# A change to a kernel

A Trainium2 kernel in raw Bass. Each change is traced through the code before it is run; then its result is given, and at the end why.

## The inputs

From the reference program:

~~~python
D_MODEL = 2048
BATCH = 1
SEQ = 256
DEPTH = 1
DEC_BATCH = 8
DEC_SEQ = 1
PAST_LEN = 2048
PAGE_SIZE = 128
MIX_WIDTH = D_MODEL
GLA_WIDTH = MIX_WIDTH // 2
RWKV_WIDTH = MIX_WIDTH - GLA_WIDTH
GLA_HEADS = 4
GLA_DV = GLA_WIDTH // GLA_HEADS
GLA_DK = GLA_DV // 2
GLA_KEY_WIDTH = GLA_HEADS * GLA_DK
GLA_GATE_RANK = 16
GLA_GATE_NORMALIZER = 16.0
GLA_CHUNK = 64
RWKV_HEAD = 64
RWKV_HEADS = RWKV_WIDTH // RWKV_HEAD
RWKV_W_RANK = 64
RWKV_A_RANK = 64
RWKV_G_RANK = 128
GLA_SPLITS = (GLA_KEY_WIDTH, GLA_KEY_WIDTH, GLA_WIDTH, GLA_GATE_RANK, GLA_WIDTH)
RWKV_SPLITS = (RWKV_WIDTH, RWKV_W_RANK, RWKV_WIDTH, RWKV_WIDTH, RWKV_A_RANK, RWKV_G_RANK)
GLA_COLS = sum(GLA_SPLITS)
RWKV_COLS = sum(RWKV_SPLITS)
IN_COLS = GLA_COLS + RWKV_COLS
N_GROUPS = 4
EXPERTS_PER_GROUP = 8
TOP_K_IN_GROUP = 2
EXPERT_FF = 512
NORM_EPS = 1e-6
GLA_NORM_EPS = 1e-5
RWKV_GN_EPS = 64e-5
kernel_name = 'hymba_gla_rwkv7_hmoe_adaln'
~~~

The reference program's inputs, by name, type and shape:

~~~text
x_prompt: float32 [1, 256, 2048]
x_sample: float32 [8, 1, 2048]
state_gla: float32 [1, 8, 4, 128, 256]
state_rwkv: float32 [1, 8, 16, 64, 64]
state_shift: float32 [1, 8, 3328]
c_prompt: float32 [1, 2048]
c_sample: float32 [8, 2048]
w_ada: float32 [1, 2048, 12288]
b_ada: float32 [1, 12288]
norm_mix: float32 [1, 2048]
norm_ffn: float32 [1, 2048]
w_in: float32 [1, 2048, 6416]
gla_gate_w2: float32 [1, 16, 512]
gla_gate_b: float32 [1, 512]
gla_norm: float32 [1, 256]
rwkv_mu: float32 [1, 3328]
rwkv_w0: float32 [1, 1024]
rwkv_w2: float32 [1, 64, 1024]
rwkv_a0: float32 [1, 1024]
rwkv_a2: float32 [1, 64, 1024]
rwkv_g2: float32 [1, 128, 1024]
rwkv_k_k: float32 [1, 1024]
rwkv_k_a: float32 [1, 1024]
rwkv_r_k: float32 [1, 16, 64]
rwkv_gn_w: float32 [1, 1024]
rwkv_gn_b: float32 [1, 1024]
w_out: float32 [1, 2048, 2048]
w_router_group: float32 [1, 2048, 4]
w_router_expert: float32 [1, 2048, 32]
w_exp_gate: float32 [1, 4, 8, 2048, 512]
w_exp_up: float32 [1, 4, 8, 2048, 512]
w_exp_down: float32 [1, 4, 8, 512, 2048]
norm_final: float32 [2048]
w_ada_final: float32 [2048, 4096]
b_ada_final: float32 [4096]
~~~

## The kernel

This version passes the check below. Parts that the changes do not touch are left out, as marked.

~~~python
from contextlib import ExitStack
import numpy as np
import concourse.bass as bass
from concourse import mybir
F32 = mybir.dt.float32
F32R = mybir.dt.float32r
I32 = mybir.dt.int32
ALU = mybir.AluOpType
ACT = mybir.ActivationFunctionType
AX = mybir.AxisListType
P = 128
D = 2048
KD = D // P
NP_ = 256
NS = 8
NT = NP_ + NS
TC = NP_ // P
COND = 1 + NS
CPAD = 32
BANK = 512
# ... lines 21 to 28 left out
NG, NE, FF = 4, 8, 512
NEXP = NG * NE
SLOT = 64
CAP = SLOT - NS
PASSES = -(-NP_ // CAP)
RING = 4096
MIX_SLOTS, MOE_SLOTS = 4, 6
STEPS = 6
NPAIRS = NEXP // 2
# ... lines 38 to 44 left out
M_SH1, M_SC1, M_GT1, M_SH2, M_SC2, M_GT2, M_SHF, M_SCF = range(8)
def hymba_layer(nc, x_prompt, x_sample, state_gla, state_rwkv, state_shift, c_prompt, c_sample,
# ... lines 47 to 52 left out
    with ctx:
        sems = {}
        def S(name):
            if name not in sems:
                sems[name] = ctx.enter_context(nc.semaphore(name))
            return sems[name]
# ... lines 59 to 71 left out
        def once(name):
            for sem, steps in ONCE.items():
                if name in steps.split():
                    return S(sem), steps.split().index(name) + 1
            raise KeyError(name)
        def sb(name, cols, rows=P, dt=F32):
            return ctx.enter_context(nc.sbuf_tensor(name, [rows, cols], dt))
        sizes = (("ring", (MOE_SLOTS - 1) * RING + KD * NT), ("ht", KD * NT), ("g2", 1024), ("pj", NTILE * NT))
        with ExitStack() as parts:
            ring_r, ht_r, g2_r, pj_r = (parts.enter_context(nc.sbuf_tensor(f"{name}_parts", [P, cols], F32R))
                                  for name, cols in sizes)
        ring, ht_flat, g2, pj_flat = (sb(name, cols) for name, cols in sizes)
        ta = ring[:, MIX_SLOTS * RING:MOE_SLOTS * RING]
        tb = ring[:, 2 * RING:MIX_SLOTS * RING]
        xt_flat = sb("xt", KD * NT)
        xt = xt_flat[:].rearrange("p (k n) -> p k n", n=NT)
        ht = ht_flat[:].rearrange("p (k n) -> p k n", n=NT)
        pj = pj_flat[:].rearrange("p (k n) -> p k n", n=NT)
        mod = sb("mod", 8 * KD * COND)[:].rearrange("p (s k n) -> p s k n", s=8, n=COND)
        vecs = sb("vecs", V_END)
        ident = sb("ident", P)
# ... lines 93 to 111 left out
        pb = [ctx.enter_context(nc.psum_tensor(f"pb{i}", [P, BANK], F32)) for i in range(8)]
# ... lines 113 to 185 left out
        at = [0]
        def room(cols):
            at[0] += cols
            return pj_flat[:, at[0] - cols:at[0]]
        lg_t = room(NT)[0:NG + NEXP]
        lg = room(3 * 36).rearrange("p (c n) -> p c n", n=36)
        comb = room(3 * 34).rearrange("p (c e) -> p c e", e=NEXP + 2)
        slots = room(TC * 34).rearrange("p (c e) -> p c e", e=NEXP + 2)
        wide = room(3 * NEXP).rearrange("p (c g e) -> p c g e", g=NG, e=NE)
        pick, le, oh_1, oh_2 = (room(3 * NE).rearrange("p (c e) -> p c e", e=NE) for _ in range(4))
        g_exp, oh_g = (room(3 * NG).rearrange("p (c g) -> p c g", g=NG) for _ in range(2))
        top_g, top_1, top_2, least, e2, w_1, w_2 = (room(3) for _ in range(7))
        most_f, most = room(1), room(1).bitcast(I32)
        h_tok = room(TC * D).rearrange("p (c k r) -> p c k r", c=TC, r=P)
# ... lines 200 to 217 stand in the diff
        own_w = comb[:, TC, :]
        eight = misc[:, 384:392]
        acc_s = misc[:, 392:520].rearrange("p (k n) -> p k n", n=NS)
        ms_tok = misc[:, 520:523]
        root_in = misc[:, 523:524]
        ms_all, rs_own = misc[:, 520:532], misc[:, 524:532]
        sh_rows, shs_rows = ht_flat[:, 0:D], ht_flat[:, D:D + P]
# ... lines 225 to 232 left out
        def slot(s):
            return ring[:, s * RING:(s + 1) * RING]
# ... lines 235 to 243 left out
        IN_DEST = [*range(24), TWA, TG7, *range(TK7, TK7 + 8), *range(TR, TR + 8), *range(TV7, TV7 + 8)]
# ... lines 245 to 260 left out
        block = ctx.enter_context(nc.Block())
# ... lines 262 to 264 left out
            def __call__(self, ins):
                self.n += 1
                ins.then_inc(self.sem, 1)
                self.eng.wait_ge(self.sem, self.n)
# ... lines 269 to 279 stand in the diff
        GS_BANKS = (2, 3, 4, 5)
        X_BANKS = (4, 5)
        EARLY = 2 * KD
        EARLY_AT = (TR * NT, TV7 * NT, TK7 * NT)
        EARLY_PER_TILE = (0, 1, 2, 1, 2, 1, 2, 1, 2, 2, 2, 1, 2, 2, 1, 2, 2, 1, 2, 2, 1)
        GROUPS = [slice(c * CH, (c + 1) * CH) for c in range(NCH)] + [slice(NP_, NT)]
# ... lines 286 to 292 left out
        def y_end(b):
            if b < 8:
                cols = slice((b // 2) * BANK, (b // 2 + 1) * BANK)
                return y_tok[:, b % 2, cols], sh_rows[:, cols], b % 2
            return ys_all, shs_rows, TC
        def own(x):
            return x.rearrange("p k (q s) -> p k q s", q=2)[:, :, :, NS:SLOT]
        PIECES = 8
        R2_SLOTS = (1, 2, 0)
        OUT_SLOTS = (0, 1, 2, 3)
        LEVELS = 8
        @block.sync
        def _(sp):
            def ada_load(sec):
                src = ada_src(sec)
                for i in range(8):
                    rnd, s = 2 * sec + i // 4, i % 4
                    if rnd > 0:
                        sp.wait_ge(S("ring_free"), MIX_SLOTS * (rnd - 1) + s + 1)
# ... lines 312 to 326 left out
            def in_unit(u):
# ... lines 328 to 331 left out
                else:
                    first, col = ((13, 1088), (17, 0), (21, 2112))[(u - 13) // 4]
# ... lines 334 to 351 left out
            def ada_load2(weights, sec, at, peeled=0, pieces=range(PIECES)):
                for i in pieces:
# ... lines 354 to 359 left out
                    src = weights[:, bass.ds(at * D, D)].rearrange("(k p) c -> p k c", p=P)
# ... lines 361 to 364 left out
            for tile, part, col, width in SHIFT_PARTS:
                at = tile * P + part
                sp.dma_start(ss_prompt[0, :, col:col + width], shift_out[0:1, at:at + width]).then_inc(S("ss_out"), 16)
# ... lines 368 to 373 left out
            def out_load(i):
                s = out_slot(i)
                if i >= 4:
                    sp.wait_ge(S("out_ps"), 2 * (i - 4) + 2)
# ... lines 378 to 383 left out
                sp.dma_start(slot(s).rearrange("p (k c) -> p k c", c=256),
                             w_out[0, :, i * 256:(i + 1) * 256].rearrange("(k p) c -> p k c", p=P))\
                    .then_inc(S(f"ring_full{s}"), 16)
            for i in range(8):
                out_load(i)
# ... lines 389 to 410 stand in the diff
                expert_load(0, step, step - 2)
            with sp.Fori(1, NPAIRS) as i:
                for step in range(STEPS):
                    expert_load(i, step, i * STEPS + (step - 2))
            sp.wait_ge(*once("cap_ready"))
            count = sp.value_load(most[0:1, 0:1], min_val=0, max_val=NP_)
            with sp.If(count > CAP):
                with sp.Fori(1, PASSES) as ps:
# ... lines 419 to 421 left out
            for b in (0, 1, 2, 3, 4, 5, 6, 7):
                if b in END_DVE:
                    sp.wait_ge(S("yo_d"), END_DVE.index(b) + 1)
                else:
                    sp.wait_ge(S("yo_p"), END_ACT.index(b) + 1)
                cols = slice((b // 2) * BANK, (b // 2 + 1) * BANK)
                sp.dma_start(y_prompt[0, (b % 2) * P:(b % 2 + 1) * P, cols], y_tok[:, b % 2, cols]).then_inc(S("y_out"), 16)
# ... lines 429 to 433 left out
        def _(pool):
# ... lines 435 to 452 left out
            for tile, part, col, width in SHIFT_PARTS:
                at = tile * P + part
                pool.dma_start(shift_row[:, at:at + width], state_shift[0, :, col:col + width])\
                    .then_inc(S("shift_in"), 16)
            pool.dma_start(gl_w, w_in[0, :, D:D + GATE_RANK].rearrange("(k p) c -> p k c", p=P)).then_inc(S("shift_in"), 16)
# ... lines 458 to 503 left out
            for first, last in ((0, 7), (7, 14), (14, 16)):
                at = (pj_flat[:, TWA * NT:TWA * NT + 252], pj_flat[:, TGL * NT:TGL * NT + 252], rstd[:, 0:72])[first // 7]
                at = at.rearrange("p (k c) -> p k c", c=NG + NEXP)
# ... lines 507 to 525 left out
            STEPS = 20
# ... lines 527 to 600 left out
        def _(act):
# ... lines 602 to 612 left out
            for g, group in enumerate(rows):
                at = 0
# ... lines 615 to 649 left out
            def upper(q):
                for k in range(4 * q, 4 * q + 4):
                    act.activation(ht[:, k, 0:NP_], ht[:, k, 0:NP_], ACT.Identity, bias=mod[:, M_SH1, k, 0:1],
                                   scale=gscale[:, k, 0:1]).then_inc(S("h_act"), 1)
# ... lines 654 to 661 left out
            def evac(t):
                act.wait_ge(S("in_ps"), t + 1)
                src, d = pb[t % 2][:, 0:NT], IN_DEST[t]
# ... lines 665 to 789 left out
            def rate_out(first, n):
                for i in range(first, first + n):
                    t = i % 8
                    act.wait_ge(S("rs_ps"), i + 1)
                    dst, at = ((t0, V_W0), (rb, V_A0))[i // 8]
# ... lines 795 to 877 left out
            for c in range(NCH):
# ... lines 879 to 906 left out
                for hf in range(2):
                    act.wait_ge(S("ck_sa"), c * 2 + (hf + 1))
                    act.copy(sa[:, 4 * hf:4 * hf + 4, :], eight(P_BANKS[hf])[:, 0:4, :]).then_inc(S("ck_sae"), 1)
                act.wait_ge(S("ck_y"), c * 2 + 2)
                act.copy(y8[:, :, c * CH:(c + 1) * CH], eight(3)).then_inc(S("ck_yev"), 1)
            act.wait_ge(*once("sr_ps"))
            act.copy(sr_new, eight(0)).then_inc(once("sr_evac")[0], 1)
            def out_weight_hi(t):
                s, m = out_slot(t // 2), t % 2
                act.wait_ge(S(f"ring_full{s}"), out_loads(t // 2))
                if t >= 2:
                    act.wait_ge(S("out_ps"), t - 1)
                act.copy(w_hi[:, m], weight_tile(ring, s, m)).then_inc(S("w_hi"), 1)
            def x_out(k):
                act.wait_ge(S("xT_ps"), KD + k + 1)
                act.copy(xt[:, k, 0:NP_], pb[X_BANKS[k % 2]][:, 0:NP_]).then_inc(S("xT_evac"), 1)
# ... lines 923 to 935 left out
            def mid_parts(k):
# ... lines 937 to 940 left out
                act.activation(sq_mid[k % 2], xt[:, k, :], ACT.Square).then_inc(S("sq_mid"), 1)
# ... lines 942 to 963 left out
            act.copy(lg_t, pb[6][0:NG + NEXP, 0:NT]).then_inc(once("lg_evac")[0], 1)
            mid_out(KD - 1)
            def tokens_out(c):
                act.wait_ge(*once("rs_mid"))
                act.wait_ge(S("h2t_evac"), KD)
                act.activation(h_tok[:, c], h_tok[:, c], ACT.Identity, scale=ms_tok[:, c:c + 1]).then_inc(S("h_norm"), 1)
# ... lines 970 to 975 left out
            def sh_out(b):
                act.wait_ge(S("sh_ps"), b + 1)
                if b < 4:
                    act.copy(sh_rows[:, b * BANK:(b + 1) * BANK], pb[3 + b % 4][:]).then_inc(S("sh_evac"), 1)
                else:
# ... lines 981 to 1021 stand in the diff
                with act.Fori(1, PASSES) as ps:
                    moe_act(ps)
            act.activation(root_in, root_in, ACT.Sqrt)
            for k in range(KD):
                act.wait_ge(S("m_done"), k + 1)
                act.activation(sq_end[:, k, 0:NP_], xt[:, k, 0:NP_], ACT.Square).then_inc(S("sq_end"), 1)
                act.activation(u_end[:, k, 0:NP_], xt[:, k, 0:NP_], ACT.Identity, scale=gscale[:, k, 0:1])\
                    .then_inc(S("u_act"), 1)
            act.wait_ge(*once("x2_s"))
            act.activation(sq_end[:, :, NP_:NT], xt[:, :, NP_:NT], ACT.Square).then_inc(once("sq_s")[0], 1)
# ... lines 1032 to 1043 left out
        def _(dve):
# ... lines 1045 to 1066 left out
            def rms_start(n):
                dve.wait_ge(S("ms_ps"), n)
                dve.tensor_scalar(rstd, pb[0][:, 0:NT], 1.0 / D, EPS, ALU.mult, ALU.add).then_inc(S("ms_sum"), 1)
# ... lines 1070 to 1082 left out
            def ada(sec):
                n = sec
                dve.wait_ge(S("ada_tr"), n + 1)
                src = pb[6][:].rearrange("p (j g r) -> p g j r", j=4, g=4)[:, :, :, 0:COND]
# ... lines 1087 to 1116 left out
            def evac(t):
                src, d = pb[t % 2], IN_DEST[t]
# ... lines 1119 to 1185 left out
            def level_select(l):
                dve.wait_ge(S("lv_ps"), l + 1)
                src = [pb[2 + 2 * (l % 2) + i][:].rearrange("p (h n) -> p h n", n=P) for i in range(2)]
# ... lines 1189 to 1252 left out
            for a in range(2):
                first = CPAD - NS + 4 * a
# ... lines 1255 to 1488 left out
            for i in range(2):
                ks = slice(8 + 4 * i, 12 + 4 * i)
                dve.wait_ge(S("o_hi"), i + 2)
                dve.tensor_tensor(ht_lo[:, ks, :], ht[:, ks, :], ht_hi[:, ks, :].bitcast(F32), ALU.subtract)\
                    .then_inc(S("out_lo"), 1)
            dve.wait_ge(S("consts"), N_CONSTS + N_MASKS + 1 + N_STATE + 5)
# ... lines 1495 to 1503 stand in the diff
                dve.tensor_tensor(weight_tile(ring_r, s, m), weight_tile(ring, s, m), w_hi[:, m].bitcast(F32),
                                  ALU.subtract).then_inc(S("w_lo_d"), 1)
            for t in range(KD):
                dve.wait_ge(S("out_ps"), t + 1)
                dve.wait_ge(S("xT_evac"), KD + t + 1)
                b = pb[t % 4]
                dve.scalar_tensor_tensor(out=xt[:, t, 0:NP_], in0=b[:, 0:NP_], scalar=mod[:, M_GT1, t, 0:1],
                                         in1=xt[:, t, 0:NP_], op0=ALU.mult, op1=ALU.add)
                dve.wait_ge(S("x1"), t)
                link(dve.tensor_tensor(tmp_s, b[:, NP_:NT], mod[:, M_GT1, t, 1:COND], ALU.mult))
                dve.tensor_tensor(xt[:, t, NP_:NT], xt[:, t, NP_:NT], tmp_s, ALU.add).then_inc(S("x1"), 1)
# ... lines 1515 to 1549 left out
            dve.tensor_tensor(e2, top_2, top_1, ALU.subtract).then_inc(once("rt_d2")[0], 1)
# ... lines 1551 to 1562 left out
            dve.tensor_tensor(wide, oh_1.unsqueeze(2).to_broadcast([P, 3, NG, NE]), by_g, ALU.mult).then_inc(once("routed")[0], 1)
# ... lines 1564 to 1573 left out
            dve.tensor_copy(most[:, 0:1], most_f).then_inc(once("cap_ready")[0], 1)
            link(dve.scalar_tensor_tensor(out=sl, in0=pb[1][:, 0:2 * NEXP].rearrange("p (c e) -> p c e", e=NEXP),
                                          scalar=float(NS + 1), in1=wide.rearrange("p c g e -> p c (g e)")[:, 0:TC],
                                          op0=ALU.add, op1=ALU.mult))
            link(dve.tensor_scalar(sl, sl, -1.0, None, ALU.add))
# ... lines 1579 to 1599 stand in the diff
                    dve.memset(own_w, 0.0).then_inc(S("m_next"), 1)
                    dve.wait_ge(S("m_next"), ps)
                    dve.wait_ge(S("m_ga"), ps * GA)
                moe_dispatch(ps * 17, 0)
                if isinstance(ps, int):
                    dve.tensor_copy(shs_in.rearrange("p (b k) -> p k b", k=KD), mod[:, M_SHF, :, 1:COND])\
# ... lines 1606 to 1635 stand in the diff
                with dve.Fori(1, PASSES) as ps:
                    moe_dve(ps)
            for k in range(KD):
                dve.wait_ge(S("m_last"), k + 1)
                out = pb[LAST_BANKS[k % 3]]
                dve.tensor_tensor(acc_s[:, k, :], acc_s[:, k, :], out[:, NP_:NT], ALU.add)
                dve.scalar_tensor_tensor(out=xt[:, k, 0:NP_], in0=out[:, 0:NP_], scalar=mod[:, M_GT2, k, 0:1],
                                         in1=xt[:, k, 0:NP_], op0=ALU.mult, op1=ALU.add).then_inc(S("m_done"), 1)
# ... lines 1644 to 1652 left out
            dve.tensor_tensor(xt[:, :, NP_:NT], xt[:, :, NP_:NT], acc_s, ALU.add).then_inc(once("x2_s")[0], 1)
# ... lines 1654 to 1667 left out
            dve.tensor_scalar(ms_tok[:, TC:3], pb[7][:, TC:3], 1.0 / D, EPS, ALU.mult, ALU.add).then_inc(once("rss_sum")[0], 1)
# ... lines 1669 to 1673 left out
            dve.wait_ge(S("sh_evac"), 5)
# ... lines 1675 to 1683 left out
        def _(pe):
# ... lines 1685 to 1729 left out
            def x_turn(q):
                for k in range(4 * q, 4 * q + 4):
                    if k >= 4:
                        pe.wait_ge(S("xT_evac"), k - 3)
                    bank = pb[2 + k % 4]
# ... lines 1735 to 1793 left out
            def level(l):
# ... lines 1795 to 1799 left out
                for i in range(1 if l == 0 else 2):
                    for h in range(GLA_H):
                        ks, qs = (0, 1) if l == 0 else (i, i)
# ... lines 1803 to 1834 left out
            def sample_out(j):
                h, a = j // 2, j % 2
                pe.wait_ge(S("gs_s"), j + 1)
                for g in range(4):
                    at = NP_ + 4 * a + g
# ... lines 1840 to 2264 left out
            def mid_turn(k):
# ... lines 2266 to 2269 left out
                pe.transpose(pb[7][0:NS, NP_:NP_ + P], u_mid[k % 2][:, NP_:NT], ident[:]).then_inc(S("h2t_ps"), 1)
# ... lines 2271 to 2280 left out
            for t in range(KD):
# ... lines 2282 to 2294 left out
                out_tile(t, 8 if t < 2 or t == KD - 1 else 0).then_inc(S("out_ps"), 1)
# ... lines 2296 to 2307 left out
            def sh_turn(b):
                if b >= 4:
                    pe.wait_ge(S("sh_evac"), b - 3)
                    last = pe.transpose(pb[3 + b % 4][:, 0:P], shs_in, ident[:])
                else:
                    for j in range(4):
                        last = pe.matmul(pb[3 + b % 4][:, j * P:(j + 1) * P],
                                         mod[:, M_SHF, 4 * b + j, 0:1].to_broadcast([P, P]), ident[:], start=True, stop=True)
                last.then_inc(S("sh_ps"), 1)
# ... lines 2317 to 2324 left out
            for b in range(2, 4):
                sh_turn(b)
            pe.wait_ge(*once("routed"))
            m = [wide[:, c].rearrange("p g e -> p (g e)") for c in range(TC)]
            pe.matmul(pb[1][:, 0:NEXP], mstrict[:], m[0], start=True, stop=True)
            pe.matmul(pb[1][:, NEXP:2 * NEXP], ones[:], m[0], start=True, stop=False)
            pe.matmul(pb[1][:, NEXP:2 * NEXP], mstrict[:], m[1], start=False, stop=True)
# ... lines 2332 to 2437 stand in the diff
                return last
            def last_quad(j):
                pe.wait_ge(S("sq_quad"), 3 * j + 3)
# ... lines 2441 to 2444 left out
            def last_turn(b):
# ... lines 2446 to 2450 left out
                if b >= 6:
                    before = b - 6
                    if before in END_DVE:
                        pe.wait_ge(S("yo_d"), END_DVE.index(before) + 1)
                    else:
                        pe.wait_ge(S("yo_a"), END_ACT.index(before) + 1)
                if c == TC:
                    last = pe.transpose(pb[END_BANKS[b % 6]][:, 0:P], us_all, ident[:])
                else:
                    for j in range(4):
                        last = pe.transpose(pb[END_BANKS[b % 6]][:, j * P:(j + 1) * P], u_end[:, 4 * q + j, c * P:(c + 1) * P], ident[:])
                last.then_inc(S("yo_ps"), 1)
            for k in range(KD):
                last_scatter(k)
# ... lines 2465 to 2471 stand in the diff
            last_quad(2)
            for k in range(12, KD):
                last = last_squares(k)
# ... lines 2475 to 2499 left out
    for name, shape in _OUTS:
# ... lines 2501 to 2505 left out
~~~

## The check

Each version is built for the chip and then run in the instruction-level simulator with its race detector on. The run must end, and the outputs must be finite and agree with the reference within bounds. A version can fail by a data race, a semaphore race, a deadlock, NaN or inf, wrong values, a read of memory that it has not written, or a refusal by the build. The simulator fills memory that was never written with NaN and refuses most reads of bytes that still belong to an earlier tile.

## Change 1, to the kernel above

~~~diff
--- before.py
+++ after.py
@@ -200,18 +200,19 @@
         xg = room(KD * P).rearrange("p (k s) -> p k s", s=P)
         sg_at = at[0]
         sg = room(FF)
-        sg_in_rows = sg.rearrange("p (r c) -> p c r", c=FF // P)
-        hid_t = room(FF).rearrange("p (c s) -> p c s", s=P)
-        disp = room(TC * P).rearrange("p (c s) -> p c s", c=TC)
-        w_slot = room(1)
-        y_hi, y_lo = (pj_r[:, at[0] + i * D:at[0] + (i + 1) * D] for i in range(2))
+        sg2 = sg.rearrange("p (e f) -> p e f", e=2)
+        sg_in_rows = sg.rearrange("p (e r c) -> p e c r", e=2, c=FF // P)
+        hid_t = room(FF).rearrange("p (e c s) -> p e c s", e=2, s=SLOT)
+        disp = room(TC * 2 * P).rearrange("p (c e a s) -> p c e a s", c=TC, e=2, a=2)
+        w_slot = room(2)
+        y_hi, y_lo = (pj_r[:, at[0] + i * D:at[0] + (i + 1) * D].rearrange("p (e n f) -> p e n f", e=2, n=2) for i in range(2))
         hs_tok = xg.rearrange("p k s -> p (k s)")[0:NS].rearrange("p (k r) -> p k r", r=P)
         mid_at = pj_flat[:, sg_at:sg_at + 5 * NT]
         u_mid = [mid_at[:, i * NT:(i + 1) * NT] for i in range(2)]
         sq_mid = [mid_at[:, (2 + i) * NT:(3 + i) * NT] for i in range(2)]
         sq_acc = mid_at[:, 4 * NT:5 * NT]
         assert at[0] + 2 * D <= NTILE * NT
-        pwt = g2_r[:, 0:NT]
+        pwt = g2_r[:, 0:2 * NT].rearrange("p (e n) -> p e n", e=2)
         h2s = misc[:, 0:KD * NS].rearrange("p (k n) -> p k n", n=NS)
         slot_no = misc[:, 128:256].rearrange("p (a s) -> p a s", a=2)
         own_slot = misc[0:NS, 256:384]
@@ -269,11 +270,19 @@
         def levels(flat, size):
             v = flat.rearrange("p (b n) -> p b n", n=size)
             return v, v[:, :, size // 2 - 1:size // 2].to_broadcast([P, GLA_H * NP_ // size, size])
-        GA, XG = 4 * NPAIRS + 2, 2 * NPAIRS + 1
+        GA, XG = 4 * NPAIRS + 4, 2 * NPAIRS + 2
         counts = {}
-        def moe_slot(step, q):
-            return (2, 0, 4)[step % 3] + q
+        STEP_GATE = (0, 2)
+        STEP_UP = (1, 4)
+        STEP_DOWN = (3, 5)
+        def wide_slot(step):
+            return ring[:, step % 3 * 2 * RING:(step % 3 + 1) * 2 * RING]
         GATHER_BANKS = (7, 0, 1, 7)
+        FIRST_BANKS = (7, 2, 4, 6)
+        SCATTER_GROUPS = [(8 * n + j, 8 * n + 4 + j, 8 * n + j + 1, 8 * n + 5 + j) for n in range(2) for j in (0, 2)]
+        def y_block(y, k, e):
+            r = slice(SLOT * (k // 4 % 2), SLOT * (k // 4 % 2) + SLOT)
+            return r, y[r, e, k // 8, k % 4 * P:(k % 4 + 1) * P]
         MS_BANKS = (4, 5, 0, 1)
         LAST_BANKS = (0, 1, 2)
         GO_BANKS = (3, 4, 5, 2)
@@ -389,22 +398,17 @@
             sp.wait_ge(*once("sr_ps"))
             sp.wait_ge(S("ck_s"), 2 * NCH)
             def expert_load(pair, step, freed=None):
-                for q in range(2):
-                    s = moe_slot(step, q)
-                    if freed is not None:
-                        sp.wait_ge(S("m_step"), freed)
-                    elif s < MIX_SLOTS:
-                        sp.wait_ge(S("out_ps"), 8 + 2 * OUT_SLOTS.index(s) + 2)
-                    else:
-                        sp.wait_ge(S("out_ps"), KD)
-                    half, w = step % 2, (w_exp_gate, w_exp_up, w_exp_down)[step // 2]
-                    src = w[0].rearrange("g e a b -> (g e) a b")[bass.ds(pair * 2 + q, 1)]
-                    if step < 4:
-                        src = src.rearrange("o (p k) f -> p (o k) f", p=P)[:, 8 * half:8 * half + 8, :]
-                    else:
-                        src = src.rearrange("o (p k) f -> p (o k) f", p=P)[:, 2 * half:2 * half + 2, :]
-                    sp.dma_start(slot(s).rearrange("p (k f) -> p k f", f=src.shape[2]), src)\
-                        .then_inc(S(f"m_full{s}"), 16)
+                if freed is not None:
+                    sp.wait_ge(S("m_step"), freed)
+                elif step == 0:
+                    sp.wait_ge(S("out_ps"), 12)
+                else:
+                    sp.wait_ge(S("out_ps"), KD)
+                w, e = [(w, e) for w, steps in ((w_exp_gate, STEP_GATE), (w_exp_up, STEP_UP), (w_exp_down, STEP_DOWN))
+                        for e, at in enumerate(steps) if at == step][0]
+                src = w[0].rearrange("g e a b -> (g e) a b")[bass.ds(pair * 2 + e, 1)].rearrange("o (p k) f -> p (o k) f", p=P)
+                sp.dma_start(wide_slot(step).rearrange("p (k f) -> p k f", f=src.shape[2]), src)\
+                    .then_inc(S(f"m_full{step % 3}"), 16)
             for step in range(3):
                 expert_load(0, step)
             for step in range(3, STEPS):
@@ -981,41 +985,52 @@
                     act.copy(shs_rows, pb[3 + b % 4][:, 0:P]).then_inc(S("sh_evac"), 1)
             for b in range(4):
                 sh_out(b)
-            def moe_gather_out(ga, b):
+            def moe_gather_out(ga, b, bank):
                 act.wait_ge(S("m_ga"), ga + (b + 1))
                 for j in range(4):
                     k = 4 * b + j
                     last = act.activation(own(xg[:, k:k + 1, :]),
-                                          own(pb[GATHER_BANKS[b]][:, j * P:(j + 1) * P].rearrange("p (k s) -> p k s", s=P)),
+                                          own(pb[bank][:, j * P:(j + 1) * P].rearrange("p (k s) -> p k s", s=P)),
                                           ACT.Identity, bias=shx[:, k, 0:1])
                 last.then_inc(S("m_xga"), 1)
+            def moe_pair(t, ga):
+                def gate_out(e):
+                    act.wait_ge(S("m_step"), t * STEPS + STEP_GATE[e] + 1)
+                    act.activation(sg2[:, e], pb[0][:, e * 256:(e + 1) * 256], ACT.Silu).then_inc(S("m_sg"), 1)
+                def hidden_out(e):
+                    act.wait_ge(S("m_hp"), t * 2 + e + 1)
+                    act.copy(hid_t[:, e], pb[6][:, e * 256:(e + 1) * 256].rearrange("p (c s) -> p c s", s=SLOT))\
+                        .then_inc(S("m_ht"), 1)
+                def down_out(e):
+                    for n in range(2):
+                        if n == 0:
+                            act.wait_ge(S("m_yb"), t * 2 + e + 1)
+                        else:
+                            act.wait_ge(S("m_step"), t * STEPS + STEP_DOWN[e] + 1)
+                        act.copy(y_hi[:, e, n, :], pb[2 + 2 * e + n][:]).then_inc(S("m_yh"), 1)
+                gate_out(0)
+                act.wait_ge(S("m_wt"), t + 1)
+                act.copy(pwt[:, :, 0:NP_], pb[7][:].rearrange("p (e n) -> p e n", e=2)).then_inc(S("m_wte"), 1)
+                hidden_out(0)
+                gate_out(1)
+                down_out(0)
+                moe_gather_out(ga + 4, 0, GATHER_BANKS[0])
+                hidden_out(1)
+                moe_gather_out(ga + 4, 2, GATHER_BANKS[2])
+                down_out(1)
             def moe_act(ps):
-                moe_gather_out(ps * GA, 0)
+                moe_gather_out(ps * GA, 0, FIRST_BANKS[0])
+                moe_gather_out(ps * GA, 2, FIRST_BANKS[2])
                 if isinstance(ps, int):
                     sh_out(4)
-                    act.activation(y_hi, xt[:, 0:8, 0:NP_], ACT.Copy, scale=0.0)
-                    for n in range(4):
-                        act.activation(y_lo[:, n * BANK:(n + 1) * BANK], xt[:, 0:2, 0:NP_], ACT.Copy, scale=0.0)\
-                            .then_inc(S("m_yl"), 1)
-                if isinstance(ps, int):
                     act.wait_ge(*once("cap_ready"))
                     counts["act"] = act.value_load(most[0:1, 0:1], min_val=0, max_val=NP_)
-                with act.Fori(0, NPAIRS) as i:
-                    t = ps * NPAIRS + i
-                    moe_gather_out(ps * GA + i * 4, 2)
-                    act.wait_ge(S("m_step"), t * STEPS + 2)
-                    act.activation(sg, pb[0][:], ACT.Silu).then_inc(S("m_sg"), 1)
-                    act.wait_ge(S("m_wt"), t + 1)
-                    act.copy(pwt[:, 0:NP_], pb[7][:, 0:NP_]).then_inc(S("m_wte"), 1)
-                    moe_gather_out(ps * GA + i * 4 + 4, 0)
-                    act.wait_ge(S("m_hp"), t + 1)
-                    act.copy(hid_t, pb[6][:].rearrange("p (c s) -> p c s", s=P)).then_inc(S("m_ht"), 1)
-                    for n in range(4):
-                        if n < 3:
-                            act.wait_ge(S("m_yb"), t * 3 + n + 1)
-                        else:
-                            act.wait_ge(S("m_step"), t * STEPS + 6)
-                        act.copy(y_hi[:, n * BANK:(n + 1) * BANK], pb[2 + n][:]).then_inc(S("m_yh"), 1)
+                    moe_pair(0, 0)
+                    with act.Fori(1, NPAIRS) as i:
+                        moe_pair(i, i * 4)
+                else:
+                    with act.Fori(0, NPAIRS) as i:
+                        moe_pair(ps * NPAIRS + i, ps * GA + i * 4)
             moe_act(0)
             count = counts["act"]
             with act.If(count > CAP):
@@ -1495,9 +1510,9 @@
             dve.memset(lg, 0.0)
             dve.memset(slots, -1.0)
             dve.memset(comb, 0.0)
-            for c in range(TC):
-                dve.tensor_scalar(pwt[:, c * P:(c + 1) * P], ident[:], 0.0, None, ALU.mult)
-            link(dve.tensor_tensor(pwt[:, NP_:NT], ident[:, 0:NS], ident[:, SLOT:SLOT + NS], ALU.add))
+            for e in range(2):
+                last = dve.tensor_tensor(pwt[:, e, NP_:NT], ident[:, 0:NS], ident[:, SLOT:SLOT + NS], ALU.add)
+            link(last)
             def out_weight_lo(t):
                 dve.wait_ge(S("w_hi"), IN_TILES + t + 1)
                 s, m = out_slot(t // 2), t % 2
@@ -1579,21 +1594,46 @@
             def moe_dispatch(n, t):
                 for q in range(2):
                     for c in range(TC):
-                        last = dve.tensor_scalar(disp[:, c, q * SLOT:(q + 1) * SLOT], slot_no[:, 0, :],
+                        last = dve.tensor_scalar(disp[:, c, q], slot_no,
                                                  slots[:, c, bass.ds(t * 2 + q, 1)], None, ALU.is_equal)
                 last.then_inc(S("m_dp"), 1)
-            def moe_gather_out(ga, b):
+            def moe_gather_out(ga, b, bank):
                 dve.wait_ge(S("m_ga"), ga + (b + 1))
-                dve.tensor_tensor(own(xg[:, 4 * b:4 * b + 4, :]), own(pb[GATHER_BANKS[b]][:].rearrange("p (k s) -> p k s", s=P)),
+                dve.tensor_tensor(own(xg[:, 4 * b:4 * b + 4, :]), own(pb[bank][:].rearrange("p (k s) -> p k s", s=P)),
                                   shx[:, 4 * b:4 * b + 4, 0:1].unsqueeze(3).to_broadcast([P, 4, 2, CAP]), ALU.add)\
                     .then_inc(S("m_xgd"), 1)
             def moe_add(t):
-                for k in range(KD):
-                    dve.wait_ge(S("m_sc"), t * KD + (k + 1))
-                    out = pb[2 + k % 4]
-                    dve.tensor_tensor(acc_s[:, k, :], acc_s[:, k, :], out[:, NP_:NT], ALU.add)
-                    dve.scalar_tensor_tensor(out=xt[:, k, 0:NP_], in0=out[:, 0:NP_], scalar=mod[:, M_GT2, k, 0:1],
-                                             in1=xt[:, k, 0:NP_], op0=ALU.mult, op1=ALU.add).then_inc(S("m_add"), 1)
+                for g, ks in enumerate(SCATTER_GROUPS):
+                    for i, k in enumerate(ks):
+                        dve.wait_ge(S("m_sc"), (t - 1) * NE + (2 * g + i // 2 + 1))
+                        out = pb[2 + i]
+                        dve.tensor_tensor(acc_s[:, k, :], acc_s[:, k, :], out[:, NP_:NT], ALU.add)
+                        dve.scalar_tensor_tensor(out=xt[:, k, 0:NP_], in0=out[:, 0:NP_], scalar=mod[:, M_GT2, k, 0:1],
+                                                 in1=xt[:, k, 0:NP_], op0=ALU.mult, op1=ALU.add).then_inc(S("m_add"), 1)
+            def moe_pair(t, i, n, ga, first=False):
+                def hidden(e):
+                    dve.wait_ge(S("m_sg"), t * 2 + e + 1)
+                    dve.wait_ge(S("m_step"), t * STEPS + STEP_UP[e] + 1)
+                    dve.scalar_tensor_tensor(out=sg2[:, e], in0=sg2[:, e], scalar=w_slot[:, e:e + 1],
+                                             in1=pb[1][:, e * 256:(e + 1) * 256], op0=ALU.mult, op1=ALU.mult)\
+                        .then_inc(S("m_hid"), 1)
+                def down_lo(e):
+                    for b in range(2):
+                        dve.wait_ge(S("m_yh"), t * 4 + 2 * e + b + 1)
+                        dve.tensor_tensor(y_lo[:, e, b, :], pb[2 + 2 * e + b][:], y_hi[:, e, b, :].bitcast(F32), ALU.subtract)\
+                            .then_inc(S("m_yl"), 1)
+                if not first:
+                    moe_add(t)
+                dve.wait_ge(S("m_wt"), t + 1)
+                dve.tensor_copy(w_slot, pb[6][:, 0:2]).then_inc(S("m_ws"), 1)
+                moe_dispatch(n + 1, i + 1)
+                dve.wait_ge(S("m_ws"), t + 1)
+                hidden(0)
+                down_lo(0)
+                hidden(1)
+                moe_gather_out(ga + 4, 1, GATHER_BANKS[1])
+                moe_gather_out(ga + 4, 3, GATHER_BANKS[3])
+                down_lo(1)
             def moe_dve(ps):
                 if not isinstance(ps, int):
                     dve.tensor_scalar(sl, sl, -float(CAP), None, ALU.add)
@@ -1606,30 +1646,16 @@
                         .then_inc(once("shs_in_ready")[0], 1)
                     dve.scalar_tensor_tensor(out=gscale[:, :, :], in0=mod[:, M_SCF], scalar=1.0, in1=vec(V_NFIN, KD, COND),
                                              op0=ALU.add, op1=ALU.mult)
-                moe_gather_out(ps * GA, 1)
+                moe_gather_out(ps * GA, 1, FIRST_BANKS[1])
+                moe_gather_out(ps * GA, 3, FIRST_BANKS[3])
                 if isinstance(ps, int):
                     counts["dve"] = dve.value_load(most[0:1, 0:1], min_val=0, max_val=NP_)
-                with dve.Fori(0, NPAIRS) as i:
-                    t = ps * NPAIRS + i
-                    moe_gather_out(ps * GA + i * 4, 3)
-                    moe_add(t)
-                    dve.wait_ge(S("m_wt"), t + 1)
-                    for q in range(2):
-                        r = slice(SLOT * q, SLOT * q + SLOT)
-                        last = dve.tensor_copy(w_slot[r, :], pb[6][r, q:q + 1])
-                    last.then_inc(S("m_ws"), 1)
-                    moe_dispatch(ps * 17 + i + 1, i + 1)
-                    dve.wait_ge(S("m_ws"), t + 1)
-                    dve.wait_ge(S("m_sg"), t + 1)
-                    dve.wait_ge(S("m_step"), t * STEPS + 4)
-                    dve.scalar_tensor_tensor(out=sg, in0=sg, scalar=w_slot, in1=pb[1][:], op0=ALU.mult, op1=ALU.mult)\
-                        .then_inc(S("m_hid"), 1)
-                    moe_gather_out(ps * GA + i * 4 + 4, 1)
-                    for n in range(4):
-                        dve.wait_ge(S("m_yh"), t * 4 + n + 1)
-                        cols = slice(n * BANK, (n + 1) * BANK)
-                        dve.tensor_tensor(y_lo[:, cols], pb[2 + n][:], y_hi[:, cols].bitcast(F32), ALU.subtract)\
-                            .then_inc(S("m_yl"), 1)
+                    moe_pair(0, 0, 0, 0, first=True)
+                    with dve.Fori(1, NPAIRS) as i:
+                        moe_pair(i, i, i, i * 4)
+                else:
+                    with dve.Fori(0, NPAIRS) as i:
+                        moe_pair(ps * NPAIRS + i, i, ps * 17 + i, ps * GA + i * 4)
             moe_dve(0)
             count = counts["dve"]
             with dve.If(count > CAP):
@@ -2332,106 +2358,163 @@
             pe.matmul(pb[1][:, 2 * NEXP:3 * NEXP], ones[:], m[0], start=True, stop=False)
             pe.matmul(pb[1][:, 2 * NEXP:3 * NEXP], ones[:], m[1], start=False, stop=True).then_inc(once("rk_ps")[0], 1)
             pe.wait_ge(*once("cap_ready"))
-            def moe_gather(b):
-                bank = pb[GATHER_BANKS[b]]
+            def moe_gather(b, bank):
                 for j in range(4):
                     for c in range(TC):
-                        last = pe.matmul(bank[:, j * P:(j + 1) * P], h_tok[:, c, 4 * b + j, :], disp[:, c, :],
+                        last = pe.matmul(pb[bank][:, j * P:(j + 1) * P], h_tok[:, c, 4 * b + j, :], disp[:, c, :, 0, :],
                                          start=(c == 0), stop=(c == TC - 1))
                 last.then_inc(S("m_ga"), 1)
-            def scatter_tile(k):
-                out = pb[2 + k % 4][:, 0:NT]
-                pe.matmul(out, y_lo[:, k * P:(k + 1) * P], pwt, start=True, stop=False)
-                return pe.matmul(out, y_hi[:, k * P:(k + 1) * P], pwt, start=False, stop=True)
-            def moe_scatter(t, ks):
-                for k in ks:
-                    if k >= 4:
-                        pe.wait_ge(S("m_add"), t * KD + (k - 3))
-                    scatter_tile(k).then_inc(S("m_sc"), 1)
-            def moe_step(t, step):
-                for q in range(2):
-                    s = moe_slot(step, q)
-                    pe.wait_ge(S(f"m_full{s}"), (t * 2 + step // 3 + 1) * 16)
-                if step < 4:
-                    w = [slot(moe_slot(step, q)).rearrange("p (k f) -> p k f", f=FF) for q in range(2)]
-                    for j in range(8):
-                        k = step % 2 * 8 + j
-                        for q in range(2):
-                            last = pe.matmul(pb[step // 2][SLOT * q:SLOT * q + SLOT, :], xg[:, k, SLOT * q:SLOT * q + SLOT],
-                                             w[q][:, j, :], start=(k == 0), stop=(k == KD - 1))
+            def moe_scatter(t, g):
+                ks = SCATTER_GROUPS[g]
+                for a in range(2):
+                    for n, (e, y) in enumerate([(e, y) for e in range(2) for y in (y_lo, y_hi)]):
+                        for i in (2 * a, 2 * a + 1):
+                            r, block = y_block(y, ks[i], e)
+                            last = pe.matmul(pb[2 + i][:, 0:NT], block, pwt[r, e, :], start=(n == 0), stop=(n == 3))
+                    last.then_inc(S("m_sc"), 1)
+            def moe_full(t, step):
+                pe.wait_ge(S(f"m_full{step % 3}"), (t * 2 + step // 3 + 1) * 16)
+            def moe_in(step, e, bank, k0, k1):
+                w = wide_slot(step).rearrange("p (k f) -> p k f", f=FF)
+                for k in range(k0, k1):
+                    for h in range(2):
+                        last = pe.matmul(pb[bank][SLOT * h:SLOT * h + SLOT, e * 256:(e + 1) * 256],
+                                         xg[:, k, SLOT * e:SLOT * e + SLOT], w[:, k, h * 256:(h + 1) * 256],
+                                         start=(k == 0), stop=(k == KD - 1))
+                if k1 == KD:
+                    last.then_inc(S("m_step"), 1)
+            def moe_down(step, e):
+                w = wide_slot(step).rearrange("p (k f) -> p k f", f=D)
+                for n in range(2):
+                    for c in range(4):
+                        for h in range(2):
+                            at = (2 * n + h) * BANK
+                            last = pe.matmul(pb[2 + 2 * e + n][SLOT * h:SLOT * h + SLOT, :], hid_t[:, e, c, :],
+                                             w[:, c, at:at + BANK], start=(c == 0), stop=(c == 3))
+                    last.then_inc(S("m_step" if n else "m_yb"), 1)
+            def moe_turn(e):
+                for c in range(4):
+                    for h in range(2):
+                        r = slice(SLOT * h, SLOT * h + SLOT)
+                        last = pe.matmul(pb[6][r, e * 256 + c * SLOT:e * 256 + (c + 1) * SLOT], sg_in_rows[r, e, c, :],
+                                         ident[r, r], start=True, stop=True)
+                last.then_inc(S("m_hp"), 1)
+            def moe_places(i):
+                for e in range(2):
+                    for c in range(TC):
+                        twice = disp[:, c, e].rearrange("p a s -> p (a s)")
+                        pe.matmul(pb[6][:, e:e + 1], twice, comb[:, c, bass.ds(i * 2 + e, 1)], start=(c == 0), stop=False)
+                    pe.matmul(pb[6][:, e:e + 1], own_slot, comb[0:NS, TC, bass.ds(i * 2 + e, 1)], start=False, stop=True)
+                for e in range(2):
+                    for c in range(TC):
+                        twice = disp[:, c, e].rearrange("p a s -> p (a s)")
+                        last = pe.transpose(pb[7][:, e * 256 + c * P:e * 256 + (c + 1) * P], twice, ident[:])
+                last.then_inc(S("m_wt"), 1)
+            def moe_pair(t, i, n, xg_out, first=False):
+                moe_full(t, 0)
+                pe.wait_ge(S("m_xga"), xg_out + 1)
+                if first:
+                    moe_gather(1, FIRST_BANKS[1])
+                    moe_in(0, 0, 0, 0, 4)
+                    pe.wait_ge(S("sh_evac"), 4)
+                    moe_gather(2, FIRST_BANKS[2])
+                    pe.wait_ge(S("m_xgd"), xg_out + 1)
+                    moe_in(0, 0, 0, 4, 8)
+                    moe_gather(3, FIRST_BANKS[3])
+                    pe.wait_ge(S("m_xga"), xg_out + 2)
+                    moe_in(0, 0, 0, 8, 12)
+                    pe.wait_ge(*once("shs_in_ready"))
+                    sh_turn(4)
+                    pe.wait_ge(S("m_xgd"), xg_out + 2)
+                    moe_in(0, 0, 0, 12, KD)
                 else:
-                    w = [slot(moe_slot(step, q)).rearrange("p (k f) -> p k f", f=D) for q in range(2)]
-                    for n in range(4):
-                        for j in range(2):
-                            c = (step - 4) * 2 + j
-                            for q in range(2):
-                                last = pe.matmul(pb[2 + n][SLOT * q:SLOT * q + SLOT, :], hid_t[:, c, SLOT * q:SLOT * q + SLOT],
-                                                 w[q][:, j, n * BANK:(n + 1) * BANK], start=(c == 0), stop=(c == 3))
-                        if step == 5 and n < 3:
-                            last.then_inc(S("m_yb"), 1)
-                last.then_inc(S("m_step"), 1)
+                    pe.wait_ge(S("m_xgd"), xg_out + 1)
+                    moe_in(0, 0, 0, 0, 7)
+                    pe.wait_ge(S("m_yl"), t * 4)
+                    moe_in(0, 0, 0, 7, 8)
+                    moe_scatter(t, 0)
+                    pe.wait_ge(S("m_xga"), xg_out + 2)
+                    pe.wait_ge(S("m_xgd"), xg_out + 2)
+                    moe_in(0, 0, 0, 8, KD - 1)
+                    pe.wait_ge(S("m_add"), (t - 1) * KD + 4)
+                    moe_in(0, 0, 0, KD - 1, KD)
+                    moe_scatter(t, 1)
+                moe_full(t, 1)
+                moe_in(1, 0, 1, 0, 5)
+                if not first:
+                    pe.wait_ge(S("m_add"), (t - 1) * KD + 8)
+                moe_in(1, 0, 1, 5, 6)
+                if not first:
+                    moe_scatter(t, 2)
+                moe_in(1, 0, 1, 6, 10)
+                if not first:
+                    pe.wait_ge(S("m_add"), (t - 1) * KD + 12)
+                moe_in(1, 0, 1, 10, 11)
+                if not first:
+                    moe_scatter(t, 3)
+                moe_places(i)
+                moe_in(1, 0, 1, 11, KD)
+                moe_full(t, 2)
+                moe_in(2, 1, 0, 0, 7)
+                pe.wait_ge(S("m_hid"), t * 2 + 1)
+                moe_in(2, 1, 0, 7, 8)
+                moe_turn(0)
+                moe_in(2, 1, 0, 8, KD)
+                moe_full(t, 3)
+                pe.wait_ge(S("m_ht"), t * 2 + 1)
+                if first:
+                    pe.wait_ge(S("sh_evac"), 5)
+                else:
+                    pe.wait_ge(S("m_add"), (t - 1) * KD + KD)
+                moe_down(3, 0)
+                moe_full(t, 4)
+                moe_in(4, 1, 1, 0, KD)
+                pe.wait_ge(S("m_wte"), t + 1)
+                pe.wait_ge(S("m_dp"), n + 2)
+                moe_gather(0, GATHER_BANKS[0])
+                pe.wait_ge(S("m_sg"), t * 2 + 2)
+                pe.wait_ge(S("m_hid"), t * 2 + 2)
+                moe_gather(1, GATHER_BANKS[1])
+                moe_turn(1)
+                moe_gather(2, GATHER_BANKS[2])
+                pe.wait_ge(S("m_xga"), xg_out + 3)
+                moe_gather(3, GATHER_BANKS[3])
+                moe_full(t, 5)
+                pe.wait_ge(S("m_ht"), t * 2 + 2)
+                moe_down(5, 1)
             def moe_pe(ps):
                 pe.wait_ge(S("m_dp"), ps * 17 + 1)
-                if not isinstance(ps, int):
-                    pe.wait_ge(S("m_hid"), ps * NPAIRS)
+                if isinstance(ps, int):
+                    pe.wait_ge(S("h_norm"), TC)
+                    moe_gather(0, FIRST_BANKS[0])
+                    counts["pe"] = pe.value_load(most[0:1, 0:1], min_val=0, max_val=NP_)
+                    moe_pair(0, 0, 0, 0, first=True)
+                    with pe.Fori(1, NPAIRS) as i:
+                        moe_pair(i, i, i, i * 2)
+                else:
+                    pe.wait_ge(S("m_hid"), ps * NPAIRS * 2)
+                    pe.wait_ge(S("m_yl"), ps * NPAIRS * 4)
                     pe.wait_ge(S("m_xga"), ps * XG)
                     pe.wait_ge(S("m_xgd"), ps * XG)
-                else:
-                    pe.wait_ge(S("h_norm"), TC)
-                moe_gather(0)
-                moe_gather(1)
-                if isinstance(ps, int):
-                    pe.wait_ge(*once("shs_in_ready"))
-                    sh_turn(4)
-                if isinstance(ps, int):
-                    counts["pe"] = pe.value_load(most[0:1, 0:1], min_val=0, max_val=NP_)
-                with pe.Fori(0, NPAIRS) as i:
-                    t, n, xg_out = ps * NPAIRS + i, ps * 17 + i, ps * XG + i * 2
-                    pe.wait_ge(S("m_xga"), xg_out + 1)
-                    pe.wait_ge(S("m_xgd"), xg_out + 1)
-                    moe_step(t, 0)
-                    moe_gather(2)
-                    moe_gather(3)
-                    pe.wait_ge(S("m_yl"), t * 4 + 4)
-                    moe_scatter(t, range(0, 5))
-                    pe.wait_ge(S("m_xga"), xg_out + 2)
-                    pe.wait_ge(S("m_xgd"), xg_out + 2)
-                    moe_step(t, 1)
-                    moe_scatter(t, range(5, 10))
-                    moe_step(t, 2)
-                    moe_scatter(t, range(10, KD))
-                    for c in range(TC):
-                        pe.matmul(pb[6][:, 0:2], disp[:, c, :], comb[:, c, bass.ds(i * 2, 2)], start=(c == 0), stop=False)
-                    pe.matmul(pb[6][:, 0:2], own_slot, comb[0:NS, TC, bass.ds(i * 2, 2)], start=False, stop=True)
-                    for c in range(TC):
-                        last = pe.transpose(pb[7][:, c * P:(c + 1) * P], disp[:, c, :], ident[:])
-                    last.then_inc(S("m_wt"), 1)
-                    moe_step(t, 3)
-                    pe.wait_ge(S("m_wte"), t + 1)
-                    pe.wait_ge(S("m_dp"), n + 2)
-                    moe_gather(0)
-                    pe.wait_ge(S("m_hid"), t + 1)
-                    for c in range(4):
-                        last = pe.transpose(pb[6][:, c * P:(c + 1) * P], sg_in_rows[:, c, :], ident[:])
-                    last.then_inc(S("m_hp"), 1)
-                    moe_gather(1)
-                    pe.wait_ge(S("m_ht"), t + 1)
-                    pe.wait_ge(S("m_add"), t * KD + KD)
-                    moe_step(t, 4)
-                    moe_step(t, 5)
+                    for b in range(4):
+                        moe_gather(b, FIRST_BANKS[b])
+                    with pe.Fori(0, NPAIRS) as i:
+                        moe_pair(ps * NPAIRS + i, i, ps * 17 + i, ps * XG + i * 2)
             moe_pe(0)
             count = counts["pe"]
             with pe.If(count > CAP):
                 with pe.Fori(1, PASSES) as ps:
                     moe_pe(ps)
-                pe.wait_ge(S("m_yl"), PASSES * NPAIRS * 4 + 4)
+                pe.wait_ge(S("m_yl"), PASSES * NPAIRS * 4)
             def last_scatter(k):
-                pe.wait_ge(S("m_yl"), NPAIRS * 4 + k // 4 + 1)
+                pe.wait_ge(S("m_yl"), NPAIRS * 4 - 1 + k // 8)
                 if k >= 3:
                     pe.wait_ge(S("m_done"), k - 2)
                 out = pb[LAST_BANKS[k % 3]][:, 0:NT]
-                pe.matmul(out, y_lo[:, k * P:(k + 1) * P], pwt, start=True, stop=False)
-                pe.matmul(out, y_hi[:, k * P:(k + 1) * P], pwt, start=False, stop=True).then_inc(S("m_last"), 1)
+                for n, (e, y) in enumerate([(e, y) for e in range(2) for y in (y_lo, y_hi)]):
+                    r, block = y_block(y, k, e)
+                    last = pe.matmul(out, block, pwt[r, e, :], start=(n == 0), stop=(n == 3))
+                last.then_inc(S("m_last"), 1)
             def last_sums(x, start, stop):
                 for c in range(TC):
                     last = pe.matmul(pb[SUM_BANKS[c]][:, c:c + 1], x[:, c * P:(c + 1) * P], ones[:, 0:1], start=start, stop=stop)
@@ -2465,7 +2548,7 @@
                 if k in (8, 9):
                     last_turn(k - 8)
                 if k == 12:
-                    pe.wait_ge(S("m_yl"), NPAIRS * 4 + 2)
+                    pe.wait_ge(S("m_yl"), NPAIRS * 4)
                     last_turn(2)
                 if k in (7, 11):
                     last_quad(k // 4 - 1)
~~~

### Trace

1. The hunks, in order.
 - Buffers: `sg2`, `sg_in_rows` and `hid_t` are split by expert `e`; `disp` grows to 512 columns, `w_slot` to 2; `y_hi`/`y_lo` become (e, n, f); `pwt` covers `g2_r[:, 0:528]`.
 - Constants: `GA` is 68, `XG` is 34; `STEP_*`, `wide_slot`, `FIRST_BANKS` (7, 2, 4, 6), `SCATTER_GROUPS` and `y_block` are new.
 - sync: one DMA of 8192 columns per step, on `m_full0..2`.
 - act: `moe_pair`, with pair 0 peeled and the zeroing of `y` gone.
 - dve: the `pwt` start, a doubled dispatch, grouped adds, and `moe_pair`.
 - pe: the steps run per expert, with scatter by 64-row blocks, `moe_turn`, `moe_places` and new waits at the end.

2. Space. From `lg_t` to `most` come 781 columns, then 4096 + 2048 + 512 + 512 + 512 + 2 = 8463 in all; adding 2·2048 gives 12559. `IN_DEST` names 24 + 2 + 24 = 50 tiles, and if they are distinct, `NTILE*NT` is at least 13200. `pwt` needs 528 of 1024. Other users of `g2` columns 264:528 are in left-out lines. The ring has 5·4096 + 4224 = 24704 columns; three wide slots need 24576. These fit.

3. Does a load overwrite weights still in use? Step 0 covers slots 0 and 1, whose last output loads are i=4 (tiles 8, 9) and i=5 (tiles 10, 11); `out_ps` 12 covers both. Steps 1 and 2 wait for 16. Step 3 waits for `m_step` 1, the end of step 0. Pair 1 step 0 waits for 6-2=4, the end of pair 0 step 3, which held that slot. The target (t*2 + step//3 + 1)*16 is 16 then 32 for pair 0, and 512 for step 5 of pair 15. A later load on one semaphore starts only after PE has consumed the earlier one. Ordered.

4. Is the arithmetic the same? `moe_in` puts f = 256h + j at rows 64h, columns 256e + j. In `sg_in_rows`, j = 4r + c. `moe_turn` writes row 64h + r, which is f//4 with c = f%4; `w_exp_down` is split `(p k)` with k=4, so `hid_t[:, e, c, :]` meets `w[:, c]`. `moe_down` puts column block 2n+h in bank 2+2e+n, half h. `y_block` reads k//8 = n and k//4%2 = h: k=5 gives n=0, h=1. `disp[:, c, e]` holds the slots twice, so transposed rows 0–63 and 64–127 of `pwt[:, e]` are equal. Its last eight columns are the two shifted identities added. `disp` needs both halves of `slot_no`; their writes are left out. The values agree.

5. Can unwritten `y` or `pwt` be read? The zeroing and the columns 0:256 initialisation are removed, but pair 0 uses `first=True` and scatters nothing. At t=1, `pe.wait_ge(S("m_yl"), t * 4)` needs 4, all four `down_lo` writes. DVE's `hidden(0)` needs `m_sg` only, but those `down_lo` writes follow `m_yh`, which ACT issues after the `pwt` copy. Both are written before the read.

6. Gathers, first pair. Banks 7, 2, 4, 6 are used. `sh_evac` 4 precedes banks 4 and 6; `m_xgd` 2 covers bank 6 before `moe_places`; `m_xga` 1 covers bank 7. `sh_turn(4)` uses bank 3, and `sh_evac` 5 precedes `moe_down(3, 0)`. Within the pair, bank 7 serves b=0 and b=3: `m_xga` 3 stands between. At t=1, xg_out=2: `m_xgd` 3 clears bank 0 before step 0, `m_xga` 4 clears bank 1 before step 1, `m_xgd` 4 clears bank 7 before the transposes. At t=15 the first target is 31, matching 2 + 14·2 + 1.

7. Does anything wait in a circle? PE's step 2 stops at `m_hid` 1; DVE needs `m_sg` 1 and `m_step` 2, both earlier on PE and ACT. Then `moe_turn(0)`, `hidden_out(0)`, `m_ht` 1, step 3, `down_out(0)`, `down_lo(0)`, and step 4 feeds `hidden(1)`. PE waits for `m_hid` 2 after gather 0; ACT passes `gate_out(1)` and `down_out(0)` before needing gather 0. `hidden_out(1)` follows `moe_turn(1)`, and only gather 3 waits for `m_xga`, met earlier. In the first pass `shs_in_ready` precedes DVE's gather reads. No cycle.

8. Scatter and adds. Each group gives 2 `m_sc` and 4 `m_add`. (t-1)*NE works since NE=8 equals four groups of two. Group 1 waits for `m_add` 4 at t=1, group 2 for 8, group 3 for 12, and step 3 for 16. Each pair of blocks uses different row halves in different banks, so no two row tiles share a bank. The Trainium skill on PSUM warns against exactly that sharing. `moe_turn`'s two halves differ in row tile yet write disjoint quadrants.

9. Two groups in one bank: `moe_in` for e=1 starts with `start` in bank 0 after e=0 has finished all 16 k. The PSUM page says the flag clears bits, not data, so columns 0:256 survive. The same holds for `pb[6]` columns 0 and 1.

10. Is ACT's `gate_out(0)` read of `pb[0][:, 0:256]` ordered before PE's step 2 writes `pb[0][:, 256:512]`? ACT waits for `m_step` t*6+1. Between step 0 and step 2 PE waits only on `m_add` and `m_full`; `m_hid` comes after k=0..6. No printed wait ties them. Bytes are disjoint, but the PSUM page says a collision goes by bank and quadrant. In time, ACT has nothing before this read once `m_yl` has passed, and PE does 32 fp32 matmuls of step 1 first, plus scatters for t≥1; ACT reads 256 columns. Overlap is far away, though not excluded by a semaphore. This remains open if the detector asks for bank order.

11. Other shared banks: `hidden(0)` on bank 1 is closed before step 4 by `m_hid`; `hidden_out(0)` on bank 6 by `m_ht` before `moe_turn(1)`; the `w_slot` read by `m_hid` before `moe_turn(0)`; the `pwt` copy by `m_wte`. DVE and ACT on banks 2–5 are chained by `m_yh`.

12. Reuse in SBUF: `xg` is rewritten only after gather results, issued behind step 4's matmuls, and the PE page says matmuls complete in program order. `disp` is rewritten after `m_wt`. `hid_t` and `sg2` follow `m_hp` and `m_step`. `w_slot` has a wait on `m_ws` before use.

13. End: `last_scatter` waits for 63 for k<8: that third `m_yl` of pair 15 is e=1, n=0, so both experts' n=0 are ready; k≥8 waits for 64. Banks 0 and 1 were evacuated earlier on DVE and ACT, before `down_lo(1)`. `m_yl` now has only DVE as its source.

14. Weighing. Values, counts and waits close. The riskiest new access is step 2 in bank 0 beside the gate read: disjoint bytes and well apart in time, but not tied by a semaphore. `pe.wait_ge(S("m_hid"), t * 2 + 1)` closes it only from k=7 on. The forecast is a pass, with a bank conflict as the main doubt.

Verdict before the run: it passes the check (chance of passing: 66 in 100).

### Result

The version failed with a data race.

~~~text
PsumBankConflict: PSUM bank conflict (core 0): PE WRITE(pb0) and the earlier Activation READ(pb0) both use PSUM bank 0, partitions 0-31, and nothing orders them: the earlier instruction is Activation instruction #476 and engine PE is only synchronized with Activation instructions through #474.
Prior Instruction I-1979 : ACT Activation wait:S[m_step]>=1 out=[dt.float32@pj_set+6925:[[13464, 128], [1, 256]]] in=[dt.float32@pb0_set:[[512, 128], [1, 256]], 0, 1, 0] func=ActivationFunctionType.Silu  update:S[m_sg]++1
Current Instruction I-10972 :  PE Matmult wait:S[m_full2]>=16 out=[dt.float32@pb0_set+256:[[512, 64], [1, 256]]] in=[dt.float32@ring_set+16384:[[24704, 128], [1, 256]], dt.float32@pj_set+4941:[[13464, 128], [1, 64]]] start_tensor_calc=True stop_tensor_calc=False tile_size=(128, 64) tile_position=(0, 0) 
~~~

## Trying a fix

Step 10: Activation #476 is `gate_out(0)`, waiting `m_step` 1; the PE write at `pb0_set+256` starts step 2, unordered by `m_sg`. PE needs that wait first. Likewise, later passes' `moe_scatter(t, 0)` writes bank 4 before `m_xga` covers gather 2's ACT read.

~~~diff
--- before.py
+++ after.py
@@ -2456,4 +2456,5 @@
                 moe_in(1, 0, 1, 11, KD)
                 moe_full(t, 2)
+                pe.wait_ge(S("m_sg"), t * 2 + 1)
                 moe_in(2, 1, 0, 0, 7)
                 pe.wait_ge(S("m_hid"), t * 2 + 1)
@@ -2499,4 +2500,5 @@
                     for b in range(4):
                         moe_gather(b, FIRST_BANKS[b])
+                    pe.wait_ge(S("m_xga"), ps * XG + 2)
                     with pe.Fori(0, NPAIRS) as i:
                         moe_pair(ps * NPAIRS + i, i, ps * 17 + i, ps * XG + i * 2)
~~~

`m_sg` t*2+1 is raised by `gate_out(0)`, which needs only step 0 of the pair, so the wait ends and orders bank 0 before step 2. The `m_xga` wait counts two ACT gather reads that need only the four gathers already issued. No circle or count changes. What remains is a fault in left-out lines, such as another user of `g2` or of `SUM_BANKS`; the other printed bank reuses close by their waits. Chance of passing: 85 in 100.

The patched version passed the check.

The pass confirms that the `m_sg` wait cures the reported conflict; the patched version was not run on a chip. It gives up the freedom of step 2 to start during the gate read. The `m_xga` hunk was not tested alone and is not proven by the run. It is needed only in the first pair of each later pass, where gather 2 uses bank 4; pair 0 of the first pass scatters nothing, and in the other pairs that gather uses bank 1.

## Why change 1 failed

The rule that decides it is the Trainium skill's on PSUM: order between engines goes by bank × quadrant, so disjoint columns do not help.

Before the change both up steps wrote `pb[step // 2]`, bank 1, and the first write to bank 0 after the gate steps was `moe_gather(1)`, behind `m_hid`.

On a chip an overlap is `PSUM_COLLISION` with wrong data; the 32 matmuls of step 1 make it unlikely but do not exclude it.

The trace in hindsight. Step 10 found the exact pair and the missing order: "No printed wait ties them." It then went wrong by weighing time: "Overlap is far away", with the case left open "if the detector asks for bank order". Step 14 made a pass of it. Two printed facts decided against that: the check fails a version for a data race, and the rule that step 10 itself cites goes by bank and quadrant. The gap before step 2 is not an order.

Step 10 also tied ACT's readiness to `m_yl`, which says something only for t≥1; pair 0, the pair that failed, has no such wait on PE, and ACT's preceding work there is `moe_gather_out`, `sh_out(4)` and the `cap_ready` load. Step 5 says `hidden(0)` "needs `m_sg` only"; it also waits for `m_step`. Neither slip changes the outcome.

Step 6 follows the gathers of the first pair and of t=1, but not the start of a later pass, where the gathers use `FIRST_BANKS` and `moe_pair` runs without `first=True`. There `moe_scatter(t, 0)` comes before the wait for `xg_out + 2` on `m_xga`, so it can overwrite bank 4 before ACT has read it. The run reported no such fault; it follows from the printed lines.

To carry over. When a change makes one engine write any columns of a PSUM bank × quadrant that another engine also reads or writes, look for a chain of semaphore waits that orders the two accesses, since disjoint columns and intervening matmuls do not order one engine against another.
